# A change to a kernel

A Trainium2 kernel in Tile. Each change is traced through the code before it is run; then its result is given, and at the end why.

## The inputs

From the reference program:

~~~python
D_MODEL = 1024
BATCH = 1
SEQ = 512
DEPTH = 2
HEAD_DIM = 64
N_SB_HEADS = 4
N_MOBA_HEADS = 4
N_MLA_HEADS = 4
N_NSA_HEADS = 4
N_MEM_HEADS = 4
MEM_LEN = 256
BRANCH_W = 4 * HEAD_DIM
N_BRANCHES = 5
Q_BLOCK = 128
MOBA_BLOCK = 256
MOBA_TOPK = 3
MLA_Q_RANK = 256
MLA_KV_RANK = 128
MLA_NOPE = 64
MLA_ROPE = 32
MLA_V = 64
ROPE_THETA = 10000.0
NSA_CMP_LEN = 32
NSA_CMP_STRIDE = 16
NSA_SEL_LEN = 64
NSA_TOPN = 16
NSA_WINDOW = 512
NSA_PHI_HIDDEN = 128
N_GROUPS = 4
EXPERTS_PER_GROUP = 4
N_EXPERTS = N_GROUPS * EXPERTS_PER_GROUP
D_EXPERT = 256
TOPK_IN_GROUP = 2
DEEPNORM_ALPHA = (2.0 * DEPTH) ** 0.25
DEEPNORM_BETA = (8.0 * DEPTH) ** -0.25
LN_EPS = 1e-5
RMS_EPS = 1e-6
NEG = -1e30
BIG = 1e30
IN_TOTAL = sum(IN_SIZES)
IN_SPLITS = tuple(int(c) for c in np.cumsum(IN_SIZES)[:-1])
kernel_name = 'hybrid_gated_sparse_mixers_hmoe'
~~~

The reference program's inputs, by name, type and shape:

~~~text
x: float32 [1, 512, 1024]
mem: float32 [1, 256, 1024]
w_in: float32 [2, 1024, 2860]
g_cq: float32 [2, 256]
g_ckv: float32 [2, 128]
w_uq: float32 [2, 256, 384]
w_ukv: float32 [2, 128, 512]
nsa_pe: float32 [2, 32, 64]
w_phi_k1: float32 [2, 2048, 128]
w_phi_k2: float32 [2, 128, 64]
w_phi_v1: float32 [2, 2048, 128]
w_phi_v2: float32 [2, 128, 64]
w_mem_kv: float32 [2, 1024, 512]
w_br: float32 [2, 5, 256, 1024]
w_gate: float32 [2, 5, 1024, 1024]
b_gate: float32 [2, 5, 1024]
w_out: float32 [2, 1024, 1024]
ln1_g: float32 [2, 1024]
ln1_b: float32 [2, 1024]
w_rg: float32 [2, 1024, 4]
b_rg: float32 [2, 4]
w_re: float32 [2, 4, 1024, 4]
b_re: float32 [2, 4, 4]
w_up: float32 [2, 16, 1024, 512]
w_down: float32 [2, 16, 256, 1024]
ln2_g: float32 [2, 1024]
ln2_b: float32 [2, 1024]
~~~

## The kernel

This version passes the check below. Parts that the changes do not touch are left out, as marked.

~~~python
import math
from contextlib import ExitStack
import numpy as np
import concourse.bass as bass
import concourse.tile as tile
from concourse import mybir
F32 = mybir.dt.float32
F32R = mybir.dt.float32r
BF16 = mybir.dt.bfloat16
I32 = mybir.dt.int32
U32 = mybir.dt.uint32
AF = mybir.ActivationFunctionType
ALU = mybir.AluOpType
AX = mybir.AxisListType
P = 128
D = 1024
S = 512
NT = 4
KT = 8
DEPTH = 2
# ... lines 21 to 26 left out
CAP = 112
NE = 16
DE = 256
SLOPES = [2.0 ** (-2.0 * (h + 1)) for h in range(4)]
def host_constants():
# ... lines 32 to 42 left out
    half = 16
# ... lines 44 to 60 left out
    c["iota"] = np.tile(np.arange(CAP, dtype=np.float32), (P, 1))
    return c
class Trunk:
    def __init__(self, tc, A, C, out, dbg=None, upto=None):
        self.tc, self.nc, self.A, self.C, self.out = tc, tc.nc, A, C, out
# ... lines 66 to 73 left out
    def sb(self, pool, shape, tag, dt=F32):
        return pool.tile(shape, dt, tag=tag, name=self.nm(tag))
    def ps(self, tag, shape=(P, 512)):
        return self.pp[tag].tile(list(shape), F32, tag=tag, name=self.nm(tag))
    def hi(self, out, in_, scale=None, eng="act"):
        nc = self.nc
        if eng == "act":
            if scale is None:
                nc.scalar.copy(out, in_)
            elif isinstance(scale, float):
                nc.scalar.activation(out, in_, AF.Copy, scale=scale)
            else:
                nc.scalar.activation(out, in_, AF.Copy, scale=scale)
        else:
            if scale is None:
                nc.vector.tensor_copy(out, in_)
            else:
                nc.vector.tensor_scalar(out, in_, scale, None, ALU.mult)
    def lo(self, out, in_, hi, scale=None, eng="dve"):
        nc = self.nc
        e = nc.vector if eng == "dve" else nc.gpsimd
        if scale is None:
            e.tensor_tensor(out, in_, hi.bitcast(F32), ALU.subtract)
        else:
            e.scalar_tensor_tensor(out, in_, scale, hi.bitcast(F32), ALU.mult, ALU.subtract)
    def mm(self, out, lhsT, rhs, start, stop):
        self.nc.tensor.matmul(out, lhsT, rhs, start=start, stop=stop)
# ... lines 101 to 104 left out
    def tr(self, out, in_, k=P):
        self.nc.tensor.transpose(out, in_, self.ident[:k, :k])
    def load_w(self, src, shape, tag="rw", pool=None):
        t = self.sb(pool or self.wp, [P, 1024 if tag == "rw" else 256], tag)
# ... lines 109 to 123 left out
        self.lo(l, raw, h, eng=eng)
# ... lines 125 to 127 left out
    def fm_tile(self, wh, wl, M=P, N=S, x=None, cut=1):
# ... lines 129 to 156 left out
        its = [(g, kk) for g in range(2) for kk in range(4)]
# ... lines 158 to 174 left out
    def k_pair(self, ps, n=S):
# ... lines 176 to 183 left out
    def v_split(self, ps, nh=4):
# ... lines 185 to 189 left out
    def score_block(self, i, L, passes, strip, slope=1.0, gate=None, causal=False):
# ... lines 191 to 199 left out
        st = self.sb(self.ap, [P, 4], "st")
# ... lines 201 to 215 left out
        t = self.ps("pt")
# ... lines 217 to 227 left out
        o = self.sb(self.gp, [P, 2, S], "oh", F32R)
# ... lines 229 to 233 left out
        return self.sb(self.gp, [P, S], "oo")
    def pt_tiles(self):
        h = self.sb(self.ap, [P, 13 * P], "pth", F32R)
        l = self.sb(self.ap, [P, 13 * P], "ptl", F32R)
        return h, l
    def causal_dst(self, pt, i, rev=False):
# ... lines 240 to 251 left out
    def causal_head(self, passes, vt, strip=0, slope=1.0):
        pt = self.pt_tiles()
# ... lines 254 to 257 left out
        pv = self.ps("pv")
# ... lines 259 to 263 left out
    def mem_kv(self, l):
        A = self.A
        self.mk, self.mv = [], []
        mt = [self.sb(self.ap, [P, 2, MEM], "qk", F32R) for _ in range(KT)]
        for t in range(2):
            raw = self.load_w(A["mem"][0, t * P : (t + 1) * P, :], (D,))
            for g in range(2):
                x = self.ps(("pt", "s")[t])
                for j in range(4):
                    k = 4 * g + j
                    self.tr(x[:, j * P : (j + 1) * P], raw[:, k * P : (k + 1) * P])
                for j in range(4):
                    h = mt[4 * g + j][:, 0, t * P : (t + 1) * P]
                    self.hi(h, x[:, j * P : (j + 1) * P])
                    self.lo(mt[4 * g + j][:, 1, t * P : (t + 1) * P], x[:, j * P : (j + 1) * P], h)
        yield
        x = [self._K([m[:, i] for m in mt]) for i in range(2)]
        w = A["w_mem_kv"][l]
        for _ in self.tm_chunk(w, 256, lambda t, ps: self.mv.append(self.v_split(ps)), x, 2):
            pass
        yield
        for j in range(2):
            h, lw = self.split_w(self.load_w(self.cols(w, j * P, P), (KT, P)))
            self.mk += self.k_pair(self.fm_tile(h, lw, N=MEM, x=x), MEM)
        yield
# ... lines 289 to 299 left out
    def mem_att(self, l, out):
        for pr in range(2):
            o32 = self.o_tile()
            out.append(o32)
            for hh in range(2):
                h = 2 * pr + hh
                q, k = self.mq[h], self.mk[h]
                pt = self.pt_tiles()
# ... lines 308 to 310 left out
                pv = self.ps("pv")
# ... lines 312 to 317 left out
    def sb_v(self, l, outer="k"):
        self.sv = []
        yield from self.tm_chunk(self.A["w_in"][l], 512, lambda t, ps: self.sv.append(self.v_split(ps)), outer=outer)
# ... lines 321 to 328 left out
        for _ in self.fm_chunk(w, 0, useq):
            pass
        yield
        for _ in self.fm_chunk(w, 256, usek):
            pass
        yield
    def sb_att(self, l, out):
        nc = self.nc
        for pr in range(2):
            o32 = self.o_tile()
            out.append(o32)
            for hh in range(2):
                h = 2 * pr + hh
                passes = self.std_passes(self.sq[h], self.sk[h])
                pt = self.pt_tiles()
# ... lines 344 to 358 left out
                pv = self.ps("pv")
# ... lines 360 to 371 left out
        for _ in self.fm_chunk(w, 768, useq):
            pass
        yield
        for _ in self.fm_chunk(w, 1024, usek):
            pass
        yield
        for _ in self.tm_chunk(w, 1280, lambda t, ps: self.bv.append(self.v_split(ps))):
            pass
        yield
    def moba_att(self, l, out):
        for pr in range(2):
            o32 = self.o_tile()
            out.append(o32)
            for hh in range(2):
                h = 2 * pr + hh
                q, k = self.bq[h], self.bk[h]
                pv = self.causal_head(self.std_passes(q, k), lambda j: self.bv[j][:, h, :], 0, SLOPES[h])
# ... lines 389 to 391 left out
    def mla_qkv(self, l):
# ... lines 393 to 418 left out
        u = self.sb(self.wp, [P, 2, 1024], "wh", F32R)
# ... lines 420 to 436 left out
        gp = self.ps("s")
# ... lines 438 to 452 left out
                cc[j] = self.sb(self.ap, [P, 2, S], "cp", F32R)
# ... lines 454 to 511 left out
    def mla_att(self, l, out):
        for pr in range(2):
            o32 = self.o_tile()
            out.append(o32)
            for hh in range(2):
# ... lines 517 to 522 left out
                pv = self.causal_head(passes, lambda j: self.lv[j][:, h, :], 1)
# ... lines 524 to 617 left out
        for _ in self.fm_chunk(w, 1952, useq):
            pass
        yield
    def nsa_att(self, l, out):
# ... lines 622 to 638 left out
        st = self.sb(self.ap, [P, 3, 16], "cst")
# ... lines 640 to 650 left out
        pc = self.sb(self.ap, [P, 2, S], "cp", F32R)
        self.to_pt(sc, 4, [pc[:, m, :].rearrange("p (b q) -> p b q", q=P) for m in range(2)])
        for pr in range(2):
            o32 = self.o_tile()
            out.append(o32)
            for hh in range(2):
# ... lines 657 to 659 left out
                for m in range(2):
                    pt = self.pt_tiles()
# ... lines 662 to 666 left out
                pv = self.ps("pv")
                self.mm(pv, self.vc[:, h, :], pc[:, 0, :], True, False)
                self.mm(pv, self.vc[:, h, :], pc[:, 1, :], False, False)
                for m in range(2):
                    self.causal_pv(pv, pts[m], lambda j, m=m: self.nv[j][:, m, :], False, m == 1)
                self.pv_out(pv, o32, self.H2[hh])
                yield
            self.dump(f"o_nsa{pr}_{l}", o32)
    def gates(self, l, b, o, first):
        nc, A = self.nc, self.A
        if first:
            self.mg = self.sb(self.base, [P, KT, S], "mg")
        os = [self.o_split(x) for x in o]
        for f in range(KT):
            bh, bl = self.split_w(self.load_w(A["w_br"][l, b][:, f * P : f * P + P].rearrange("(k p) f -> p k f", p=P), (2, P), "rb", self.gp), "bh", pool=self.gp)
            h, lw = self.split_w(self.load_w(self.cols(A["w_gate"][l, b], f * P, P), (KT, P)))
            gp = self.fm_tile(h, lw)
            t = self.sb(self.gp, [P, S], "gt")
            nc.scalar.activation(t, gp, AF.Tanh, bias=self.bgh[:, b * 8 + f : b * 8 + f + 1], scale=0.5)
            bp = self.ps("f")
            for k in range(2):
                self.mm3(bp, bh[:, k, :], bl[:, k, :], *os[k], k == 0, k == 1)
            m = self.mg[:, f, :]
            if first:
                nc.vector.scalar_tensor_tensor(m, t, 1.0, bp, ALU.add, ALU.mult)
            else:
                nc.vector.scalar_tensor_tensor(t, t, 1.0, bp, ALU.add, ALU.mult)
                i = nc.gpsimd.tensor_tensor(m, m, t, ALU.add)
                if l == 0 and b in (1, 2):
                    self.fill_rows(8 * b - 8 + f, i)
            yield
    def setup(self):
        nc, C = self.nc, self.C
        cp = self.cp
        def ld(name, shape, src=None, tag=None):
            t = cp.tile(shape, F32, tag=tag or name, name=tag or name)
            nc.sync.dma_start(t, C[name] if src is None else src)
            return t
        self.ident = ld("mats", [P, P], C["mats"][:, 0, :], "ident")
        self.zeros = cp.tile([P, 1], F32, tag="zeros", name="zeros")
        nc.vector.memset(self.zeros, 0.0)
        self.ones = cp.tile([P, 2], F32, tag="ones", name="ones")
        nc.vector.memset(self.ones, 1.0)
        self.mhalf = cp.tile([P, 16], F32, tag="mhalf", name="mhalf")
        nc.vector.memset(self.mhalf, -0.5)
        self.onesb = cp.tile([P, P], BF16, tag="onesb", name="onesb")
        nc.vector.memset(self.onesb, 1.0)
        self.trib = cp.tile([P, P], BF16, tag="trib", name="trib")
        self.gate = cp.tile([P, NT, 12], F32, tag="gate", name="gate")
        self.ld = ld
    def setup_rest(self):
        C, ld = self.C, self.ld
# ... lines 719 to 725 left out
        self.nc.sync.dma_start(tri, C["mats"][:, 1, :])
        self.nc.vector.tensor_copy(self.trib, tri)
    def layer_cols(self, l):
# ... lines 729 to 735 left out
        ps = self.ps("f")
        self.nc.tensor.transpose(ps[:, 0:59], r[0:59, :], self.ident[:59, :59])
        self.pcol = self.sb(self.rp, [P, 59], "pcol")
        nc.vector.tensor_copy(self.pcol, ps[:, :59])
        self.bgh = self.sb(self.rp, [P, 40], "bgh")
        nc.vector.tensor_scalar(self.bgh, ps[:, :40], 0.5, None, ALU.mult)
    def x_tile(self, src, t, tag="f"):
        for g in range(2):
            x = self.ps(tag)
            for j in range(4):
                self.tr(x[:, j * P : (j + 1) * P], src[:, (4 * g + j) * P : (4 * g + j + 1) * P])
            v = x.rearrange("p (k q) -> p k q", q=P)
            h = self.xh[:, 4 * g : 4 * g + 4, t * P : (t + 1) * P]
            self.hi(h, v)
            self.lo(self.xl[:, 4 * g : 4 * g + 4, t * P : (t + 1) * P], v, h)
    @staticmethod
    def weave(*parts):
        at = sorted(((j + 0.5 + 0.01 * i) / n, i) for i, (g, n) in enumerate(parts) for j in range(n))
        for _, i in at:
            next(parts[i][0], None)
        for g, _ in parts:
            for _ in g:
                pass
    def start(self, l):
        A = self.A
        if l == 0:
            self.new_x()
            xs = []
            for t in range(NT):
                xs.append(self.sb(self.ap, [P, D], ("pth", "ptl", "cp", "cp")[t]))
                self.nc.sync.dma_start(xs[t], A["x"][0, t * P : (t + 1) * P, :])
            for t in range(NT):
                self.x_tile(xs[t], t, ("f", "pv")[t % 2] if t < 0 else "f")
            kv, q = self.mem_kv(l), self.mem_q(l)
            next(q)
            next(kv)
            next(q)
            self.setup_rest()
            for _ in kv:
                pass
            self.layer_cols(l)
# ... lines 777 to 790 stand in the diff
        seq = [(4, self.mem_att, 4), (0, self.sb_att, 4), (1, self.moba_att, 4), (2, self.mla_att, 4), (3, self.nsa_att, 4)]
        nxt = [(self.sb_qkv, 2), (self.moba_qkv, 3), (self.mla_qkv, 8), (self.nsa_qkv, 4), None]
        outs = []
        for n, (b, att, na) in enumerate(seq):
            outs.append((b, []))
            parts = [(att(l, outs[n][1]), na)]
            if n > 0:
                parts.append((self.gates(l, *outs[n - 1], n == 1), 8))
            if nxt[n] is not None:
                parts.append((nxt[n][0](l), nxt[n][1]))
            self.weave(*parts)
        return outs[-1]
# ... lines 803 to 805 left out
    def fill_rows(self, n, after):
        with self.tc.issue_after(after.ins):
            self.nc.gpsimd.dma_start(self.xd[n * CAP : (n + 1) * CAP, :].rearrange("p (a c) -> p a c", c=S),
                                     self.rope[:CAP].unsqueeze(1).to_broadcast([CAP, 2, S]))
    def norm(self, st, eps=LN_EPS):
        nc = self.nc
        mv = self.sb(self.rp, [P, 4], "mv")
        nc.vector.bn_aggr(mv[:, 0:2], st)
        nc.vector.tensor_scalar(mv[:, 1:2], mv[:, 1:2], eps, None, ALU.add)
        nc.gpsimd.tensor_tensor(mv[:, 2:3], mv[:, 1:2], self.mhalf[:, 0:1], ALU.pow)
        nc.vector.tensor_scalar(mv[:, 0:1], mv[:, 0:1], -1.0, None, ALU.mult)
        nc.vector.tensor_tensor(mv[:, 3:4], mv[:, 0:1], mv[:, 2:3], ALU.mult)
        return mv[:, 0:1], mv[:, 2:3], mv[:, 3:4]
# ... lines 819 to 821 left out
    def ln_params(self, which, l, pool, tag):
        t = self.sb(pool, [P, 2, D], tag)
        for j, n in enumerate(("g", "b")):
            self.nc.scalar.dma_start(t[:, j, :], self.A[f"ln{which}_{n}"][l].unsqueeze(0).to_broadcast([P, D]))
        return t[:, 0, :], t[:, 1, :]
    def w_out(self, l, h_dram):
# ... lines 828 to 830 left out
        last = self.nwh + self.neh
        pieces = [(p, k) for p in range(2) for k in range(KT)]
        wt = {}
        def weights(n):
            while len(wt) < min(n, len(pieces)):
                p, k = pieces[len(wt)]
                tag, pool = self.hl_slot()
                h, lw = self.split_w(self.load_w(w[k * P : (k + 1) * P, :], (1, D)), tag, "pool" if (p, k) in self.wo_pool else "dve", pool)
# ... lines 839 to 842 left out
        for f in range(KT):
            self.hi(mh[:, f, :], mg[:, f, :], 0.5)
            self.lo(ml[:, f, :], mg[:, f, :], mh[:, f, :], 0.5)
        self.h1 = self.sb(self.base, [P, NT, D], "mg")
        self.route_start()
        with tc.tile_pool(name=f"hr{l}", bufs=1, reuse_waits="tile") as hrp:
            hrp = self.bufs(hrp)
            hrs, todo = {}, []
            def rows(t):
                hrs[t] = self.sb(hrp, [P, D], "hr")
                nc.scalar.dma_start(hrs[t], h_dram[t * P : (t + 1) * P, :])
            def tick(n=1):
                for x in list(todo):
                    x[0] -= n
                    while x[0] <= 0:
                        d = next(x[1], None)
# ... lines 859 to 862 left out
            for p in range(2):
                ts = (2 * p, 2 * p + 1)
                o = {(t, half): self.ps("pv" if t % 2 and half else "f") for t in ts for half in range(2)}
                def mul(t, half, k):
                    c = slice(512 * half, 512 * half + 512)
                    sl = slice(t * P, (t + 1) * P)
                    self.mm3(o[t, half], mh[:, k, sl], ml[:, k, sl], wt[p, k][0][:, c], wt[p, k][1][:, c], k == 0, k == KT - 1)
                    tick()
                for k in range(KT - last):
# ... lines 872 to 875 left out
                    if p == 0 and k == 0:
                        self.load_pieces(l, self.BUFS["rp"])
                        self.router_w(l, hrp)
                        gb = self.ln_params(1, l, hrp, "lnp")
                        rows(0)
                        rows(1)
                weights(8 * p + KT)
                for t in ts:
                    g = self.rows_done(t, [o[t, half] for half in range(2)], hrs[t], gb, hrp)
                    for half in range(2):
                        for k in range(KT - last, KT):
                            mul(t, half, k)
                            if p == 0 and t % 2 and half:
                                weights(8 + k - (KT - last))
                        if half == 0:
                            todo.append([next(g), g])
# ... lines 892 to 899 left out
    def rows_done(self, t, o, hr, gb, pool):
        nc = self.nc
        st = self.sb(self.rp, [P, 2, 6], "bst")
        lp = self.ps("pt")
        xT = []
        for half in range(2):
# ... lines 906 to 911 left out
        for half in range(2):
# ... lines 913 to 935 left out
    def router_w(self, l, pool):
# ... lines 937 to 941 left out
        rb = self.sb(pool, [P, 20], "h1T")
# ... lines 943 to 947 left out
        for k in range(KT):
            self.mm(o[:, :20], self.pcol[:, 51 + k : 52 + k].to_broadcast([P, P]), raw[:, k, :], k == 0, k == KT - 1)
        for k in range(KT):
            self.mm(o[:, 32:52], self.ones[:, 0:1].to_broadcast([P, P]), self.wr[:, k, :], k == 0, k == KT - 1)
        self.rb = self.sb(pool, [P, 2, 20], "rb")
        nc.vector.tensor_tensor(self.rb[:, 0, :], o[:, :20], rb, ALU.add)
        nc.vector.tensor_copy(self.rb[:, 1, :], o[:, 32:52])
    def logits_in(self, x, half, pool):
        xT = self.sb(pool, [P, 4, P], "h1T")
        ps = self.ps("s")
        for j in range(4):
            k = 4 * half + j
            self.tr(ps[:, j * P : (j + 1) * P], x[:, k * P : (k + 1) * P])
        self.nc.scalar.copy(xT, ps.rearrange("p (k q) -> p k q", q=P))
        return xT
    def logits(self, o, xT, half):
        for j in range(4):
            k = 4 * half + j
            self.mm(o[:, :20], xT[:, j, :], self.wr[:, k, :], k == 0, k == KT - 1)
    def route_start(self):
        rp = self.rp
        self.lg = self.sb(rp, [P, NT, 20], "lg")
        self.gm = self.sb(rp, [P, NT], "gm")
        self.ev = self.sb(rp, [P, NT, 2], "ev")
        self.M = self.sb(rp, [P, NT, 2, 16], "M")
        self.own = self.sb(rp, [P, NT, 16], "own")
        self.sidx = self.sb(rp, [P, NT, 2], "sidx", I32)
        self.cb = self.sb(rp, [P, NT + 1, 16], "cb", BF16)
        self.nc.vector.memset(self.cb[:, 0, :], 0.0)
        self.scat = []
    def first_max(self, v, mx):
        V = self.nc.vector
        k = self.sb(self.rp, [P, 5], "gk")
        V.tensor_reduce(mx, v, AX.X, ALU.max)
        V.scalar_tensor_tensor(k[:, 0:4], v, mx, self.prio[:, 12:], ALU.is_equal, ALU.mult)
        V.tensor_reduce(k[:, 4:5], k[:, 0:4], AX.X, ALU.max)
        return k
    def route(self, t, lg):
        rp, V = self.rp, self.nc.vector
        goh = self.sb(rp, [P, 4], "goh")
        k = self.first_max(lg[:, 0:4], self.gm[:, t : t + 1])
        V.tensor_scalar(goh, k[:, 0:4], k[:, 4:5], -3.0e38, ALU.not_equal, ALU.mult)
        el = self.sb(rp, [P, 16], "el")
        V.tensor_tensor(el.rearrange("p (g e) -> p g e", g=4), lg[:, 4:20].rearrange("p (g e) -> p g e", g=4),
                        goh.unsqueeze(2).to_broadcast([P, 4, 4]), ALU.add)
        M, v, z = self.M[:, t], self.sb(rp, [P, 2, 8], "v8"), self.sb(rp, [P, 2, 16], "z")
# ... lines 994 to 997 left out
        for c in range(2):
            V.tensor_scalar(M[:, c], z[:, 1], v[:, 1, c : c + 1], None, ALU.is_equal)
        V.tensor_copy(self.ev[:, t], v[:, 0, 0:2])
        mb = self.sb(rp, [P, 16], "mb", BF16)
        V.tensor_tensor(mb, M[:, 0], M[:, 1], ALU.add)
        V.tensor_tensor(self.cb[:, t + 1, :], self.cb[:, t, :], mb, ALU.add)
        return mb
    def places(self, t, mb):
        nc, rp = self.nc, self.rp
        V = nc.vector
        M = self.M[:, t]
        rk = self.ps("pt")
        self.mm(rk[:, :16], self.onesb, self.cb[:, t, :], True, False)
        self.mm(rk[:, :16], self.trib, mb, False, True)
        slot, tmp = self.sb(rp, [P, 16], "slot"), self.sb(rp, [P, 2, 16], "rtmp")
        rank = tmp[:, 0]
        V.tensor_scalar(slot, rk[:, :16], float(self.cap), 65536.0, ALU.is_ge, ALU.mult)
        V.tensor_tensor(rank, rk[:, :16], self.vec[:, 8:24], ALU.add)
        V.tensor_tensor(slot, slot, rank, ALU.add)
        V.scalar_tensor_tensor(self.own[:, t], mb, -65536.0, slot, ALU.mult, ALU.add)
        si = self.sb(rp, [P, 2], "si")
        V.tensor_tensor(tmp, M, slot.unsqueeze(1).to_broadcast([P, 2, 16]), ALU.mult)
        V.tensor_reduce(si, tmp, AX.X, ALU.add)
        self.routed = V.tensor_copy(self.sidx[:, t, :], si)
        for c in range(2):
            i = nc.gpsimd.indirect_dma_start(
                out=self.xd[:, :], out_offset=bass.IndirectOffsetOnAxis(ap=self.sidx[:, t, c : c + 1], axis=0),
                in_=self.h1[:, t, :], in_offset=None, bounds_check=NE * CAP - 1, oob_is_err=False)
            for o in self.scat:
                self.tc.declare_no_dep(i.ins, o.ins, reason="rows of other tokens")
            self.scat.append(i)
    def route_rest(self):
        nc, rp = self.nc, self.rp
        V = nc.vector
        tot = self.ps("pt")
        self.mm(tot[:, :16], self.onesb, self.cb[:, NT, :], True, True)
        cnt = self.sb(rp, [P, 2], "cnt")
        V.tensor_reduce(cnt[:, 0:1], tot[:, :16], AX.X, ALU.max)
        self.cnt = self.sb(rp, [P, 1], "cnti", I32)
        V.tensor_copy(self.cnt, cnt[:, 0:1])
        tmp = self.sb(self.ep, [P, NT, 2, 16], "rbig")
        tm2 = self.sb(self.ep, [P, NT, 2, 16], "rbig")
        w = self.sb(rp, [P, 8, NT, 2], "rw")
        V.tensor_tensor(tmp, self.M, self.own.unsqueeze(2).to_broadcast([P, NT, 2, 16]), ALU.mult)
        V.tensor_reduce(w[:, 0], tmp, AX.X, ALU.add)
        V.tensor_tensor(tm2, self.M.rearrange("p t c e -> p (t c) e"), self.vec[:, 8:24].unsqueeze(1).to_broadcast([P, NT * 2, 16]), ALU.mult)
        V.tensor_reduce(w[:, 1], tm2, AX.X, ALU.add)
        V.tensor_scalar(w[:, 3], w[:, 0], 0.0, None, ALU.is_ge)
        V.tensor_scalar(w[:, 2], w[:, 0], 0.0, 65536.0, ALU.min, ALU.add)
# ... lines 1047 to 1052 stand in the diff
        nc.scalar.activation(eg, eg, AF.Exp)
        V.tensor_reduce(w[:, 4, :, 0], eg, AX.X, ALU.add)
        e = w[:, 5]
        V.tensor_tensor(e, self.ev, self.ev[:, :, 0:1].to_broadcast([P, NT, 2]), ALU.subtract)
        nc.scalar.activation(e, e, AF.Exp)
        V.tensor_reduce(w[:, 4, :, 1], e, AX.X, ALU.add)
        V.tensor_tensor(w[:, 6, :, 0], w[:, 4, :, 0], w[:, 4, :, 1], ALU.mult)
        V.reciprocal(w[:, 6, :, 0], w[:, 6, :, 0])
        V.tensor_tensor(e, e, w[:, 6, :, 0:1].to_broadcast([P, NT, 2]), ALU.mult)
        wo = w[:, 7]
        self.wc = self.sb(rp, [P, NT, 2], "wc")
# ... lines 1064 to 1075 stand in the diff
        return t
    def past_capacity(self, l):
        nc, A = self.nc, self.A
        for t in range(NT):
            h1T = self.yb[:, 3, :].rearrange("p (k q) -> p k q", k=KT)
            w1 = self.yb[:, 1, :]
            for g in range(2):
                ps = self.ps("f")
                for j in range(4):
                    self.tr(ps[:, j * P : (j + 1) * P], self.h1[:, t, (4 * g + j) * P : (4 * g + j + 1) * P])
                nc.scalar.copy(h1T[:, 4 * g : 4 * g + 4, :], ps.rearrange("p (k q) -> p k q", q=P))
            for e in range(NE):
                up = self.ps("f")
                for j in range(4):
                    w = w1.rearrange("p (k f) -> p k f", k=2)
# ... lines 1091 to 1101 stand in the diff
                    nc.sync.dma_start(w1, A["w_down"][l, e, P * j : P * j + P, :])
                    for half in range(2):
                        self.mm(y[half], hT[:, j * P : (j + 1) * P], w1[:, 512 * half : 512 * half + 512], j == 0, j == 1)
                for half in range(2):
                    c = slice(512 * half, 512 * half + 512)
                    nc.vector.scalar_tensor_tensor(self.h1[:, t, c], y[half], self.ow[:, t, e : e + 1], self.h1[:, t, c], ALU.mult, ALU.add)
    def load_pieces(self, l, n):
# ... lines 1109 to 1115 stand in the diff
                nc.sync.dma_start(v, A["w_up"][l, e, 256 * j : 256 * j + 256, :].rearrange("(k p) f -> p k f", p=P))
            else:
                v = t.rearrange("p (k f) -> p k f", k=1)
                nc.sync.dma_start(v, A["w_down"][l, e, P * (j - 4) : P * (j - 3), :].rearrange("(k p) f -> p k f", p=P))
            self.pieces.append(v)
    def hl_slot(self):
        self.nhi += 1
        return ("wh", self.wp) if (self.nhi - 1) % (self.nwh + self.neh) < self.nwh else ("eh", self.pre)
    def expert_split(self, n):
        if n not in self.hl:
            tag, pool = self.hl_slot()
            self.hl[n] = self.split_w(self.pieces[n], tag, "pool" if (n % 6 in self.pool_lo if n >= self.npre else n in self.pre_pool) else "dve", pool)
        return self.hl.pop(n) if n not in range(self.npre) else self.hl[n]
    def own_rows(self, e, ts):
        if 0 in ts:
            self.xp[e] = [self.ps(("s", "f")[e]) for _ in range(2)]
        for t in ts:
            one = self.one[:, e, t]
            self.nc.vector.tensor_scalar(one, self.iota, self.own[:, t, e : e + 1], 65536.0 - CAP * e, ALU.subtract, ALU.is_equal)
            for g in range(2):
                for j in range(4):
                    k = 4 * g + j
                    self.nc.tensor.matmul(self.xp[e][g][:, j * CAP : (j + 1) * CAP], self.h1[:, t, k * P : (k + 1) * P], one,
                                          start=t == 0 and j == 0, stop=t == NT - 1, skip_group_check=True)
    def rows_in(self, e, q):
        return q.dma_start(self.yb[:CAP, 2 + e % 2, :], self.xd[e * CAP : (e + 1) * CAP, :])
    def expert_x(self, e):
        xh, xl = self.xT[:, e % 2, 0], self.xT[:, e % 2, 1]
        for g in range(2):
            if e in self.xp:
                x = self.xp[e][g]
            else:
                x = self.ps("s")
                for j in range(4):
                    k = 4 * g + j
                    self.tr(x[:, j * CAP : (j + 1) * CAP], self.yb[:CAP, 2 + e % 2, k * P : (k + 1) * P], CAP)
            v = x[:, : 4 * CAP].rearrange("p (k q) -> p k q", q=CAP)
            self.hi(xh[:, 4 * g : 4 * g + 4, :], v)
            self.lo(xl[:, 4 * g : 4 * g + 4, :], v, xh[:, 4 * g : 4 * g + 4, :])
    def expert_up(self, l, e, j):
        if j == 0:
            self.up[e] = self.ps("f")
        xh, xl = self.xT[:, e % 2, 0], self.xT[:, e % 2, 1]
        self.load_pieces(l, 6 * e + j + 1)
        h, lw = self.expert_split(6 * e + j)
        up = self.up[e][:CAP]
        for kk in range(2):
            k = 2 * j + kk
            self.mm(up, xh[:, k, :], h[:, kk, :], k == 0, False)
            self.mm(up, xh[:, k, :], lw[:, kk, :], False, False)
            self.mm(up, xl[:, k, :], h[:, kk, :], False, k == KT - 1)
    def expert_down(self, l, e, j, hT, y):
        self.load_pieces(l, 6 * e + 5 + j)
        h, lw = self.expert_split(6 * e + 4 + j)
        js = slice(j * CAP, (j + 1) * CAP)
        for half in range(2):
            c = slice(512 * half, 512 * half + 512)
            self.mm(y[half], hT[:, 0, js], h[:, 0, c], j == 0, False)
            self.mm(y[half], hT[:, 0, js], lw[:, 0, c], False, False)
            self.mm(y[half], hT[:, 1, js], h[:, 0, c], False, j == 1)
    def experts(self, l):
        nc = self.nc
        self.up = {}
        self.rows_in(3, nc.sync)
        for j in range(4):
            self.expert_up(l, 0, j)
# ... lines 1182 to 1233 stand in the diff
            for half, tag in enumerate(("mt", "mt") if n == "g" else ("mt", "krh")):
                t = self.sb(self.ap, [P, 512], tag)
                nc.scalar.dma_start(t, self.A[f"ln2_{n}"][l, 512 * half : 512 * half + 512].unsqueeze(0).to_broadcast([P, 512]))
                gb.append(t)
        last = l == DEPTH - 1
# ... lines 1239 to 1261 stand in the diff
                for j in range(2):
# ... lines 1263 to 1287 stand in the diff
            self.w_out(l, self.A["x"][0] if l == 0 else self.hd)
            with tc.tile_pool(name=f"exp{l}", bufs=1, reuse_waits="tile") as ep:
                self.ep = self.bufs(ep)
                self.slots += [(self.ep, "re")] * nre
                self.load_pieces(l, nrp + self.nrw + self.nfirst)
                i = self.rows_in(2, nc.sync)
                with tc.issue_after(i.ins):
                    self.load_pieces(l, len(self.slots))
                self.hl = {}
                with tc.issue_after(self.routed.ins):
                    self.route_rest()
# ... lines 1299 to 1313 stand in the diff
    pool_lo = (2,)
    qs = "pp"
    class _Pool:
        def __init__(self, pool, bufs):
            self.pool, self.bufs = pool, bufs
        def tile(self, shape, dt, tag, name):
            return self.pool.tile(shape, dt, tag=tag, name=name, bufs=self.bufs.get(tag, 1))
    def bufs(self, pool):
        return self._Pool(pool, self.BUFS)
    def run(self):
        tc, nc = self.tc, self.nc
        self.cap = getattr(self, "cap", CAP)
        with ExitStack() as ctx:
            self.cp = ctx.enter_context(tc.tile_pool(name="const", bufs=1))
            self.wp = self._Pool(ctx.enter_context(tc.tile_pool(name="wts", bufs=1)), dict(rw=self.nrw, wh=self.nwh))
            self.rp = self.bufs(ctx.enter_context(tc.tile_pool(name="route", bufs=1)))
# ... lines 1330 to 1336 stand in the diff
                self.pp[tag] = ctx.enter_context(tc.tile_pool(name=f"ps_{tag}", bufs=n, space=bass.MemoryType.PSUM))
# ... lines 1338 to 1351 stand in the diff
def kernel(**inputs):
    import numpy as _np
    import concourse.bacc as _bacc
    import concourse.tile as _tile
    from concourse import mybir as _mybir
    from concourse.bass_utils import run_bass_kernel_spmd as _run
    nc = _bacc.Bacc("TRN2", target_bir_lowering=False, num_devices=1)
    arrays, A, C = {}, {}, {}
    for name in _INS:
        a = _np.ascontiguousarray(inputs[name])
        arrays[f"in_{name}_dram"] = a
        A[name] = nc.dram_tensor(f"in_{name}_dram", a.shape, _mybir.dt.from_np(a.dtype), kind="ExternalInput").ap()
    for name, a in host_constants().items():
        arrays[f"const_{name}_dram"] = a
        C[name] = nc.dram_tensor(f"const_{name}_dram", a.shape, _mybir.dt.from_np(a.dtype), kind="ExternalInput").ap()
    out = nc.dram_tensor("out_0_dram", (1, S, D), _mybir.dt.float32, kind="ExternalOutput").ap()
    with _tile.TileContext(nc) as tc:
        Trunk(tc, A, C, out).run()
    r = _run(nc, [arrays], core_ids=[0])
    return r.results[0]["out_0_dram"]
~~~

## The check

Each version is built for the chip and then run in the instruction-level simulator with its race detector on. The run must end, and the outputs must be finite and agree with the reference within bounds. A version can fail by a data race, a semaphore race, a deadlock, NaN or inf, wrong values, a read of memory that it has not written, or a refusal by the build. The simulator fills memory that was never written with NaN and refuses most reads of bytes that still belong to an earlier tile. Tile gives a tile its slot at its first write; tiles of one tag take their slots in the order in which the code first writes them, while other ready work may be reordered; a deadlock over slots is found when the kernel is built.

## Change 1, to the kernel above

~~~diff
--- before.py
+++ after.py
@@ -777,14 +777,12 @@
             for _ in self.sb_v(l):
                 pass
         else:
-            for _ in self.mem_kv(l):
-                pass
-            v = self.sb_v(l, "t")
-            for t, _ in enumerate(self.combine(l - 1, [(self.ap, x) for x in ("pth", "ptl", "cp", "cp")] + [(self.gp, "oh")] * 2)):
-                if t >= self.lag:
-                    next(v)
-            for _ in v:
-                pass
+            g = dict(m=self.mem_kv(l), v=self.sb_v(l, "t"), **dict(zip("0123", self.combine(l - 1))))
+            for c in self.order:
+                next(g[c])
+            for c in "mv":
+                for _ in g[c]:
+                    pass
             for _ in self.mem_q(l, 2):
                 pass
     def mixer(self, l):
@@ -1047,6 +1045,7 @@
         V.tensor_scalar(w[:, 1], w[:, 1], float(self.cap - 1), None, ALU.add)
         V.tensor_tensor(w[:, 2], w[:, 2], w[:, 1], ALU.min)
         self.gidx = self.sb(rp, [P, NT, 2], "gidx", I32)
+        V.tensor_scalar(w[:, 2], w[:, 2], float((NE - 1) * CAP - 1), None, ALU.min)
         V.tensor_copy(self.gidx, w[:, 2])
         eg = self.sb(rp, [P, NT, 4], "eg")
         V.tensor_tensor(eg, self.lg[:, :, 0:4], self.gm.unsqueeze(2).to_broadcast([P, NT, 4]), ALU.subtract)
@@ -1064,12 +1063,16 @@
         V.tensor_scalar(e, e, 1.0 / ALPHA, None, ALU.mult)
         V.tensor_tensor(wo, e, w[:, 3], ALU.mult)
         V.tensor_tensor(self.wc, e, wo, ALU.subtract)
+        V.tensor_tensor(w[:, 1], self.wc, self.M[:, :, :, NE - 1], ALU.mult)
+        V.tensor_tensor(self.wc, self.wc, w[:, 1], ALU.subtract)
+        self.we = self.sb(rp, [P, NT], "we")
+        V.tensor_reduce(self.we, w[:, 1], AX.X, ALU.add)
         V.tensor_tensor(tmp, self.M, wo.unsqueeze(3).to_broadcast([P, NT, 2, 16]), ALU.mult)
         self.ow = self.sb(rp, [P, NT, 16], "ow")
         V.tensor_tensor(self.ow, tmp[:, :, 0], tmp[:, :, 1], ALU.add)
-    def swiglu(self, ps, pool, n=P):
+    def swiglu(self, ps, pool, tag, n=P):
         nc = self.nc
-        t = self.sb(pool, [P, DE], "sw")[:n]
+        t = self.sb(pool, [P, DE], tag)[:n]
         nc.scalar.activation(t, ps[:n, :DE], AF.Tanh, scale=0.5)
         nc.vector.scalar_tensor_tensor(t, t, 1.0, ps[:n, :DE], ALU.add, ALU.mult)
         nc.vector.tensor_tensor(t, t, ps[:n, DE : 2 * DE], ALU.mult)
@@ -1091,11 +1094,11 @@
                     nc.sync.dma_start(w, A["w_up"][l, e, 256 * j : 256 * j + 256, :].rearrange("(k p) f -> p k f", p=P))
                     for k in range(2):
                         self.mm(up, h1T[:, 2 * j + k, :], w[:, k, :], j + k == 0, j + k == 4)
-                hh = self.swiglu(up, self.ep)
+                hh = self.swiglu(up, self.gp, "gt")
                 tp = self.ps("pv")
                 for j in range(2):
                     self.tr(tp[:, j * P : (j + 1) * P], hh[:, j * P : (j + 1) * P])
-                hT = self.sb(self.ep, [P, DE], "hTf")
+                hT = self.sb(self.gp, [P, DE], "oo")
                 nc.vector.tensor_scalar(hT, tp[:, :DE], 0.5, None, ALU.mult)
                 y = [self.ps("pt"), self.ps("pt")]
                 for j in range(2):
@@ -1109,7 +1112,11 @@
         nc, A = self.nc, self.A
         while len(self.pieces) < min(n, 6 * NE):
             e, j = divmod(len(self.pieces), 6)
-            pool, tag = self.slots[len(self.pieces) % len(self.slots)]
+            pool, tag = self.slots[self.slot % len(self.slots)]
+            self.slot += 1
+            while tag == "re" and len(self.pieces) >= self.re_end:
+                pool, tag = self.slots[self.slot % len(self.slots)]
+                self.slot += 1
             t = self.sb(pool, [P, 1024], tag)
             if j < 4:
                 v = t.rearrange("p (k f) -> p k f", k=2)
@@ -1182,52 +1189,80 @@
             if j == 1:
                 self.own_rows(1, range(NT))
                 self.expert_x(1)
-        for e in range(NE):
-            more = e + 1 < NE
-            hh = self.swiglu(self.up[e], self.ep, CAP)
-            if more:
-                self.expert_up(l, e + 1, 0)
-                self.expert_up(l, e + 1, 1)
-            tp = self.ps("pv")
-            for j in range(2):
-                self.tr(tp[:, j * CAP : (j + 1) * CAP], hh[:, j * P : (j + 1) * P], CAP)
-            hT = self.sb(self.ep, [P, 2, 2 * CAP], "hT", F32R)
-            self.hi(hT[:, 0, :], tp[:, : 2 * CAP], 0.5)
-            self.lo(hT[:, 1, :], tp[:, : 2 * CAP], hT[:, 0, :], 0.5)
-            if e + 2 < NE:
-                self.expert_x(e + 2)
-                if e + 4 < NE:
-                    self.rows_in(e + 4, self.xq)
-            y = [self.ps("pt")[:CAP], self.ps("pt")[:CAP]]
-            for j in range(2):
-                self.expert_down(l, e, j, hT, y)
-            yo = self.yb[:CAP, e % 2, :]
-            rows = slice(e * CAP, (e + 1) * CAP)
+        for e in range(NE - 1):
+            self.expert_step(l, e)
+    def expert_step(self, l, e):
+        nc = self.nc
+        more = e + 1 < NE
+        hh = self.swiglu(self.up[e], *((self.ep, "sw") if more else (self.gp, "gt")), CAP)
+        if more:
+            self.expert_up(l, e + 1, 0)
+        tp = self.ps("pv")
+        for j in range(2):
+            self.tr(tp[:, j * CAP : (j + 1) * CAP], hh[:, j * P : (j + 1) * P], CAP)
+        hT = self.sb(self.ep, [P, 2, 2 * CAP], "hT", F32R) if more else self.sb(self.gp, [P, 2, 2 * CAP], "bh", F32R)
+        self.hi(hT[:, 0, :], tp[:, : 2 * CAP], 0.5)
+        self.lo(hT[:, 1, :], tp[:, : 2 * CAP], hT[:, 0, :], 0.5)
+        if more:
+            self.expert_up(l, e + 1, 1)
+        if e + 2 < NE:
+            self.expert_x(e + 2)
+            if e + 4 < NE:
+                self.rows_in(e + 4, self.xq)
+        y = [self.ps("pt")[:CAP], self.ps("pt")[:CAP]]
+        for j in range(2):
+            self.expert_down(l, e, j, hT, y)
+        yo = self.yb[:, e % 2, :] if more else self.sb(self.gp, [P, D], "oh")
+        for half in range(2):
+            c = slice(512 * half, 512 * half + 512)
+            if more or half == 0:
+                nc.scalar.copy(yo[:CAP, c], y[half])
+            else:
+                nc.vector.tensor_copy(yo[:CAP, c], y[half])
+        if more:
+            self.yq.dma_start(self.yd[e * CAP : (e + 1) * CAP, :], yo[:CAP])
+            for j in (2, 3):
+                self.expert_up(l, e + 1, j)
+        else:
+            self.y = yo
+    def last_expert(self, l):
+        nc = self.nc
+        e = NE - 1
+        one = self.sb(self.pre, [P, D], "rp")
+        iota, one = one[:, NT * CAP : (NT + 1) * CAP], one[:, : NT * CAP]
+        nc.sync.dma_start(iota, self.C["iota"])
+        for t in range(NT):
+            o = one[:, t * CAP : (t + 1) * CAP]
+            nc.vector.tensor_scalar(o, iota, self.own[:, t, e : e + 1], 65536.0 - CAP * e, ALU.subtract, ALU.is_equal)
+            nc.vector.tensor_scalar(o, o, self.we[:, t : t + 1], None, ALU.mult)
+        ys = []
+        for t in range(NT):
+            ys.append([self.sb(self.pre, [P, D], "rp") for _ in range(2)])
+            for c in range(2):
+                nc.gpsimd.indirect_dma_start(
+                    out=ys[t][c], out_offset=None, in_=self.yd[:, :],
+                    in_offset=bass.IndirectOffsetOnAxis(ap=self.gidx[:, t, c : c + 1], axis=0),
+                    bounds_check=e * CAP - 1, oob_is_err=False)
+        self.expert_step(l, e)
+        n = nc.values_load(self.cnt[0:1, 0:1], min_val=0, max_val=S)
+        with self.tc.If(n > self.cap):
+            self.past_capacity(l)
+        ps = self.ps("s")
+        for t in range(NT):
+            self.tr(ps[:CAP, t * P : (t + 1) * P], one[:, t * CAP : (t + 1) * CAP])
+        self.oneT = self.sb(self.gp, [P, S], "oo")
+        nc.scalar.copy(self.oneT[:CAP], ps[:CAP])
+        for t in range(NT):
             for half in range(2):
                 c = slice(512 * half, 512 * half + 512)
-                if more or half == 0:
-                    nc.scalar.copy(yo[:, c], y[half])
+                x, y = self.h1[:, t, c], [y[:, c] for y in ys[t]]
+                if t in self.cmb_pool:
+                    nc.scalar.activation(y[0], y[0], AF.Copy, scale=self.wc[:, t, 0:1])
+                    nc.gpsimd.tensor_tensor(x, x, y[0], ALU.add)
                 else:
-                    nc.vector.tensor_copy(yo[:, c], y[half])
-                if not more:
-                    nc.sync.dma_start(self.yd[rows, c], yo[:, c])
-            if more:
-                self.yq.dma_start(self.yd[rows, :], yo)
-            if more:
-                for j in (2, 3):
-                    self.expert_up(l, e + 1, j)
-    def gather(self, t, at):
-        ys = []
-        for c in range(2):
-            pool, tag = at[(2 * t + c) % len(at)]
-            y = self.sb(pool, [P, D], tag)
-            self.nc.gpsimd.indirect_dma_start(
-                out=y, out_offset=None, in_=self.yd[:, :],
-                in_offset=bass.IndirectOffsetOnAxis(ap=self.gidx[:, t, c : c + 1], axis=0),
-                bounds_check=NE * CAP - 1, oob_is_err=False)
-            ys.append(y)
-        return ys
-    def combine(self, l, at):
+                    nc.vector.scalar_tensor_tensor(x, y[0], self.wc[:, t, 0:1], x, ALU.mult, ALU.add)
+                nc.vector.scalar_tensor_tensor(x, y[1], self.wc[:, t, 1:2], x, ALU.mult, ALU.add)
+    def combine(self, l):
         nc = self.nc
         gb = []
         for n in ("g", "b"):
@@ -1239,23 +1274,15 @@
         if not last:
             self.new_x()
             self.layer_cols(l + 1)
-        ahead = len(at) // 2
-        ys = [self.gather(t, at) for t in range(ahead)]
-        for t in range(NT):
+        def parts(t):
             h = self.h1[:, t, :]
             st = self.sb(self.rp, [P, 2, 6], "bst")
             halves = [h[:, 512 * i : 512 * i + 512] for i in range(2)]
             for i, x in enumerate(halves):
-                y = [y[:, 512 * i : 512 * i + 512] for y in ys[t]]
-                if t in self.cmb_pool:
-                    nc.scalar.activation(y[0], y[0], AF.Copy, scale=self.wc[:, t, 0:1])
-                    nc.gpsimd.tensor_tensor(x, x, y[0], ALU.add)
-                else:
-                    nc.vector.scalar_tensor_tensor(x, y[0], self.wc[:, t, 0:1], x, ALU.mult, ALU.add)
-                nc.vector.scalar_tensor_tensor(x, y[1], self.wc[:, t, 1:2], x, ALU.mult, ALU.add)
+                o = self.ps("pt")
+                self.mm(o, self.oneT[:CAP, t * P : (t + 1) * P], self.y[:CAP, 512 * i : 512 * i + 512], True, True)
+                nc.vector.tensor_tensor(x, x, o, ALU.add)
                 nc.vector.bn_stats(st[:, i, :], x)
-            if t + ahead < NT:
-                ys.append(self.gather(t + ahead, at))
             _, r, shift = self.norm(st, LN_EPS / ALPHA ** 2)
             for i, x in enumerate(halves):
                 nc.scalar.activation(x, x, AF.Identity, bias=shift, scale=r)
@@ -1263,25 +1290,30 @@
                     (nc.gpsimd if (i, j) in self.cmb_gb else nc.vector).tensor_tensor(x, x, gb[2 * j + i], (ALU.mult, ALU.add)[j])
                 if last:
                     nc.sync.dma_start(self.out[0, t * P : (t + 1) * P, 512 * i : 512 * i + 512], x)
+            yield
             if not last:
                 nc.sync.dma_start(self.hd[t * P : (t + 1) * P, :], h)
                 if "h2" in self.dbg:
                     nc.sync.dma_start(self.dbg["h2"][t * P : (t + 1) * P, :], h)
                 self.x_tile(h, t, "s")
             yield
-    def layer(self, l):
+        return [parts(t) for t in range(NT)]
+    def open_gat(self, n):
+        st = ExitStack()
+        self.gp = self.bufs(st.enter_context(self.tc.tile_pool(name=f"gat{n}", bufs=1, reuse_waits="tile", side="right")))
+        return st
+    def layer(self, l, gat):
         nc, tc = self.nc, self.tc
-        with tc.tile_pool(name=f"gat{l}", bufs=1, reuse_waits="tile", side="right") as gp:
-            self.gp = self.bufs(gp)
-            with tc.tile_pool(name=f"att{l}", bufs=1, reuse_waits="tile") as ap:
-                self.ap = self.bufs(ap)
-                self.start(l)
-                last = self.mixer(l)
-            for _ in self.gates(l, *last, False):
-                pass
+        with tc.tile_pool(name=f"att{l}", bufs=1, reuse_waits="tile") as ap:
+            self.ap = self.bufs(ap)
+            self.start(l)
+            last = self.mixer(l)
+        for _ in self.gates(l, *last, False):
+            pass
+        gat.close()
         with tc.tile_pool(name=f"pre{l}", bufs=1, reuse_waits="tile") as pre:
             pre = self.bufs(pre)
-            self.nhi, self.pieces = 0, []
+            self.nhi, self.slot, self.pieces = 0, 0, []
             nrp, nre = self.BUFS["rp"], self.BUFS["re"]
             self.pre = pre
             self.slots = [(pre, "rp")] * nrp + [(self.wp, "rw")] * self.nrw
@@ -1299,15 +1331,16 @@
                     for j in range(self.npre):
                         self.expert_split(j)
                 self.experts(l)
-                n = nc.values_load(self.cnt[0:1, 0:1], min_val=0, max_val=S)
-                with tc.If(n > self.cap):
-                    self.past_capacity(l)
+            gat = self.open_gat(l + 1)
+            self.last_expert(l)
+        return gat
     BUFS = dict(rb=2, bh=2, gt=2, oo=4, oh=2, qk=14, v=6, ne=3, st=6, ot=2, mt=3, cp=2, uw=3,
                 wo=5, hr=3, h1T=2, mv=2, s1=2, bst=2, sw=2, hT=2, rp=18, re=4, eh=2, rtmp=2, rbig=2, y=8)
     nrw, nwh = 3, 3
     nfirst, npre = 0, 5
     pre_pool = ()
-    gap, lag = (3, 2, 8), 1
+    re_end = 94
+    gap, order = (3, 2, 8), "m01mm021v3v2v3v"
     cmb_pool, cmb_gb = (2, 3), ((1, 1),)
     wo_pool = ((1, 1), (1, 3), (1, 5))
     neh = BUFS["eh"]
@@ -1330,7 +1363,7 @@
             self.base = self._Pool(ctx.enter_context(tc.tile_pool(name="base", bufs=1)), {})
             dp = ctx.enter_context(tc.tile_pool(name="rows", bufs=1, space=bass.MemoryType.DRAM))
             self.xd = dp.tile([NE * CAP, D], F32, tag="xd", name="xd")
-            self.yd = dp.tile([NE * CAP, D], F32, tag="yd", name="yd")
+            self.yd = dp.tile([(NE - 1) * CAP, D], F32, tag="yd", name="yd")
             self.hd = dp.tile([S, D], F32, tag="hd", name="hd")
             self.pp = {}
             for tag, n in (("f", 3), ("s", 2), ("pt", 2), ("pv", 1)):
@@ -1338,14 +1371,16 @@
             self.xq = {'s': nc.sync, 'a': nc.scalar, 'p': nc.gpsimd}[self.qs[0]]
             self.yq = {'s': nc.sync, 'a': nc.scalar, 'p': nc.gpsimd}[self.qs[1]]
             self.setup()
+            gat = self.open_gat(0)
             for l in range(DEPTH):
-                self.layer(l)
+                gat = self.layer(l, gat)
                 if self.upto == f"l{l}":
                     break
             with tc.tile_pool(name="tail", bufs=1, reuse_waits="tile") as ap:
                 self.ap = self.bufs(ap)
-                for _ in self.combine(l, [(self.ap, "y")] * 8):
-                    pass
+                for c in self.combine(l):
+                    next(c)
+            gat.close()
 _INS = ["x", "mem", "w_in", "g_cq", "g_ckv", "w_uq", "w_ukv", "nsa_pe", "w_phi_k1", "w_phi_k2", "w_phi_v1", "w_phi_v2",
         "w_mem_kv", "w_br", "w_gate", "b_gate", "w_out", "ln1_g", "ln1_b", "w_rg", "b_rg", "w_re", "b_re", "w_up", "w_down",
         "ln2_g", "ln2_b"]
~~~

### Trace

1. Hunks in order.
- `start`: `mem_kv`, `sb_v` and four `combine` generators are woven by `order`.
- `route_rest`: `gidx` is clamped to 1679; `wc` loses its expert-15 part, which goes to the new tile `we`.
- `swiglu`, `past_capacity`: tiles move to `gp` tags "gt" and "oo".
- `load_pieces`: counter `slot`; tag "re" is skipped from piece 94.
- `expert_step`: experts 0 to 14 run in `exp`; expert 15 uses "gt", "bh", "oh".
- `last_expert`: `one`, `iota` and eight gather tiles on "rp"; the `If`; PSUM "s"; `oneT` on "oo".
- `combine`: a matmul into PSUM "pt" replaces the gathers.
- `open_gat`, `layer`, `run`: `gat` opens after `exp` closes; `yd` shrinks to 1680 rows; the tail takes one `next` per tile.

2. The order string "m01mm021v3v2v3v". It holds m three times, v four times, and each of 0 to 3 twice. `mem_kv` has three yields and `parts` has two, so no `next` on these raises. The body of `tm_chunk` is left out. The old loop called `next(v)` three times and then drained; four calls fit one yield per tile, NT = 4. Does `v` read an x tile not yet written? `x_tile` of tiles 0 and 1 comes at positions 6 and 8, before the first `v` at 9. Tile 2 comes at 12, before the third `v` at 13, and tile 3 at 14, before the last. In the tail, the first `next` already holds the store to `self.out`.

3. Does anything in pool `exp` get used after its `with` block ends? `last_expert` now stands one level out. `self.yb`, `self.xT` and `self.one` are allocated in lines that are left out. The printed lines give a bound: `places` and `own_rows` use such tiles around `w_out`, and `self.rows_in(2, nc.sync)` writes `self.yb` inside `exp` with no allocation printed before it, so `yb` predates `exp`. `past_capacity` may go on using it. `wc`, `we`, `ow`, `own`, `gidx` and `cnt` are in `rp`, the long-lived route pool.

4. Weight pieces. With nrp = 18, nrw = 3 and nre = 4, `slots` has 25 entries: 0–17 "rp", 18–20 "rw", 21–24 "re". Pieces 75–92 are "rp", and piece 93 has 93 % 25 = 18, so "rw". Pieces 94 and 95 land on indices 19 and 20, also "rw", so the skip never fires. The last "re" pieces are 71–74, split during experts 11 and 12 inside `exp`. Expert 15's `expert_down` loads up to 6·15+5 = 95 and then 96 pieces and splits 94 and 95 into "wh" or "eh", both in open pools.

5. Slots of "rp" in `last_expert`. All "rp" pieces through 92 are consumed by `expert_up(l, 15, 2)` in step 14. `one` and eight gather tiles are nine live tiles out of 18 slots. "rw" has three slots, and pieces 93, 94, 95 each follow readers of pieces 68–70 that are long finished. No slot cycle forms.

6. `self.up[15]` is a PSUM "f" tile, written by four `expert_up` calls in step 14 and read by `swiglu` in step 15, before the `If` asks for more "f" tiles. `y` on "pt" (two slots) is copied out into `yo` before the `If`. The "bh" tile `[P, 2, 224]` fp32r needs 1792 bytes; the tag is sized to its largest tile.

7. Gathers from `yd`. Rows e·112 to e·112+111 are written for e = 0 to 14 by `self.yq.dma_start(self.yd[...], yo[:CAP])`, which covers all 1680 rows. The index is min(own + 65536, 112e + 111, 1679), assuming `vec[:, 8:24]` holds 112e. For expert 15, rank 5, this gives 1685, clamped to 1679: a written row of expert 14, within `bounds_check` = 1679. Its weight is `wc - wc·M[15]` = 0, and 0 times a finite value is 0. Every partition of each `ys` tile is therefore filled. The gathers read the pool tile `yd` after its writes in trace order, so Tile draws the dependency.

8. `we`. `w[:, 1]` is last read in the `min` before being overwritten. `self.M[:, :, :, 15]` has shape [P, 4, 2], equal to `wc`. The reduce along X gives [P, 4]. The later `tmp = M·wo` does not touch `w[:, 1]`. An overflowed token has `wc = e - wo = 0`, so `we` is 0 and `ow` carries it.

9. The one-hot. `own = rank + 112e - 65536` for a token within capacity. `iota - own == 65536 - 1680` gives iota = rank. For a token not routed to 15, `own` ≥ 1680, and iota − own is negative, so there is no match. `iota` occupies columns 448–559 and `one` columns 0–447 of a 1024-wide tile. The DMA writes [128, 112] fp32 to fp32 with no cast. Only written columns are read.

10. The transposes write `ps[:112, t·128:(t+1)·128]` from [128, 112] inputs with the 128×128 identity, all 512 columns of one bank, and nothing accumulates. `oneT[:CAP]` is fully written by the ScalarE copy. The matmul has lhsT [112, 128] and rhs [112, 512], both fp32 from partition 0, and output [128, 512], one bank, start and stop set. The VectorE add has a single PSUM input, which the Trainium skill's page "PSUM — Partial Sum Buffer" gives as the limit. Rows of `y` for unused slots meet zero weights; they are finite for expert 15 because `fill_rows` fills n = 0–15 of `xd` from `rope`.

11. The `If`. `past_capacity` adds into `h1` before the gathered terms, as the old order did. Inside it "oo" holds `hT`; `oneT` is allocated after it. `self.y` holds one of two "oh" slots across it, and the block allocates no "oh".

12. Lifetimes into the next layer. `self.y` and `oneT` live in `gat{l+1}`, which stays open through `start(l+1)` and the tail. Their last readers, position 10 of the order, come before any `o_tile` or `o_split` of that layer. With "pt" at two slots, `mem_kv` takes one at position 1 and frees it through `hi` and `lo` before its first yield; each `parts` half frees its own through the add. `gb` takes three "mt" slots as in the lines printed, while `mem_kv` allocates on "qk".

13. Space. `gat` now coexists with `pre`, but `exp` is closed by then, and it opens on the right side while the left pools close in stack order. By the tags printed, `gat` is about 2 + 4 + 4 + 8 + 8 = 26 KiB; `exp` held 16 KiB of "re" plus "sw", "hT" and "rbig", about 22.5 KiB. The sizes of the other pools are left out, so the total cannot be formed. The tail drops the eight 4 KiB "y" slots.

14. Weighing. No printed line shows a fault that is certain. The open points are the SBUF total in step 13, the unseen `tm_chunk`, and the hand-over of `gat` bytes from `exp` and `pre`. The riskiest new access is the gather of expert-15 choices from the shrunken `yd`, closed by `V.tensor_scalar(w[:, 2], w[:, 2], float((NE - 1) * CAP - 1), None, ALU.min)`. The version is expected to pass.

Verdict before the run: it passes the check (chance of passing: 66 in 100).

### Result

The version passed the check.

## Why change 1 passed

A near version deadlocked:

~~~text
DeadlockException: Deadlock detected!
Tile f_1483_7679 (needed by I-7678, BassTileConditionalBlock from kernel.py::1231) is waiting for a slot of tag 'f' of pool 'ps_f' (bufs=3); only 1 of that tag's slots is held (by f_1466_7582), but this control-flow block can't start until as many are free as its body uses.
Tile s_1919_9958 (needed by I-9959, InstMatmult from kernel.py::106) is waiting for a slot of tag 's' of pool 'ps_s' (bufs=2); all of that tag's slots are held by s_1894_9854, s_1918_9945.
Tile rb_2135_11164 (needed by I-11165, InstDMACopy from kernel.py::116) is waiting for a slot of tag 'rb' of pool 'gat1' (bufs=2); all of that tag's slots are held by rb_2090_10921, rb_2128_11119.
[cut]
~~~

From that version to this one:

~~~diff
--- before.py
+++ after.py
@@ -1228,7 +1228,4 @@
     def last_expert(self, l):
         nc = self.nc
-        n = nc.values_load(self.cnt[0:1, 0:1], min_val=0, max_val=S)
-        with self.tc.If(n > self.cap):
-            self.past_capacity(l)
         e = NE - 1
         one = self.sb(self.pre, [P, D], "rp")
@@ -1248,4 +1245,7 @@
                     bounds_check=e * CAP - 1, oob_is_err=False)
         self.expert_step(l, e)
+        n = nc.values_load(self.cnt[0:1, 0:1], min_val=0, max_val=S)
+        with self.tc.If(n > self.cap):
+            self.past_capacity(l)
         ps = self.ps("s")
         for t in range(NT):
@@ -1364,5 +1364,5 @@
             dp = ctx.enter_context(tc.tile_pool(name="rows", bufs=1, space=bass.MemoryType.DRAM))
             self.xd = dp.tile([NE * CAP, D], F32, tag="xd", name="xd")
-            self.yd = dp.tile([NE * CAP, D], F32, tag="yd", name="yd")
+            self.yd = dp.tile([(NE - 1) * CAP, D], F32, tag="yd", name="yd")
             self.hd = dp.tile([S, D], F32, tag="hd", name="hd")
             self.pp = {}
~~~

The decisive place is the position of `with self.tc.If(n > self.cap)` in `last_expert`. The rule comes from the message: a control-flow block "can't start until as many are free as its body uses".

`past_capacity` calls `self.ps("f")` for the transposes and once per expert, 18 times per token tile. Tag "f" has three slots. The message shows one slot held and the block still refused, so the block needs all three.

The step for expert 14 leaves one "f" tile live: `self.up[15]`, filled by four `expert_up` calls and read only by `swiglu` in the step for expert 15. In the near version the `If` stood at the top of `last_expert`, ahead of `self.expert_step(l, e)`. The block waited for that slot, while the read that frees it came after the block. The held tile `f_1466_7582` is likely `self.up[15]`; the message does not name it. The waits on "s" and "rb" are likely later work stalled behind the block.

The passing version calls `self.expert_step(l, e)` before the `If`. `swiglu` releases `self.up[15]`, and the copies into `yo` release both "pt" tiles, before the block starts. The kernel before the change was protected the same way: its `If` followed `self.experts(l)`, which ran all sixteen experts. The other line that differs only sizes `yd`, a DRAM tile, and takes no slot of tag "f". The chip was not run.

The trace in hindsight. Step 6 decided it: `self.up[15]` is read before the `If` asks for "f". Step 14 ranked the `yd` gather as riskiest, while the near version broke at the `If`.

Step 3 is false in "`places` and `own_rows` use such tiles": `places` touches none of `yb`, `xT`, `one`. Step 12 is false in "`mem_kv` takes one at position 1": the `g` loop takes two "pt" tiles for t = 0. Step 4 is loose in "split during experts 11 and 12": `expert_step(l, 11)` splits all of pieces 71–74, since it also calls `expert_up` for expert 12.

Steps 2 (`tm_chunk`), 3 (allocation of `yb`), 7 and 9 (`vec[:, 8:24]`) and 13 (the "bh" size) rested on left-out lines. The result settles the SBUF total, the `v` count and the `gat` hand-over, for the build and simulator only.

To carry over. When a change moves a `tc.If` block or splits the loop before it, list the tiles of each tag that the block's body allocates which are still live at its entry. Check that their last readers stand before the block in the code, or can be reordered ahead of it, unless as many slots are free without them as its body uses.
